# A change to a kernel

A Trainium2 kernel in raw Bass. Each change is traced through the code before it is run; then its result is given, and at the end why.

## The inputs

From the reference program:

~~~python
D_MODEL = 2048
BATCH = 1
SEQ = 512
DEPTH = 1
DEC_BATCH = 8
DEC_SEQ = 8
PAST_LEN = 512
PAGE_SIZE = 128
HEAD_DIM = 128
ATTN_HEADS = 8
DIL_GROUPS = ((128, 1), (512, 4), (2048, 16))
N_DIL = len(DIL_GROUPS)
ATTN_WIDTH = ATTN_HEADS * HEAD_DIM
QKV_WIDTH = N_DIL * ATTN_WIDTH
CHUNK = 128
GMLP_GROUPS = 8
GMLP_GROUP_DIM = 128
GMLP_WIDTH = GMLP_GROUPS * GMLP_GROUP_DIM
ROPE_THETA = 10000.0
LN_EPS = 1e-5
DN_ALPHA = float(2 * DEPTH) ** 0.25
DN_BETA = float(8 * DEPTH) ** -0.25
SPLIT_SIZES = (QKV_WIDTH, QKV_WIDTH, QKV_WIDTH, ATTN_WIDTH, GMLP_WIDTH, GMLP_WIDTH, GMLP_WIDTH, D_MODEL, D_MODEL)
SPLIT_POINTS = tuple(int(s) for s in np.cumsum(SPLIT_SIZES)[:-1])
IN_WIDTH = int(sum(SPLIT_SIZES))
kernel_name = "gated_dilated_attn_gmlp_deepnorm_step"
_drawn_inputs = setup_inputs
def setup_inputs(seed: int = 0) -> dict:
    key = jax.random.key(seed)
    ks = jax.random.split(key, 24)
    f32 = jnp.float32
    def nrm(k, shape, scale):
        return jax.random.normal(k, shape, f32) * scale
    inp = {}
    inp['x_prompt'] = nrm(ks[0], (BATCH, SEQ, D_MODEL), 1.0)
    inp['x_sample'] = nrm(ks[1], (DEC_BATCH, DEC_SEQ, D_MODEL), 1.0)
    for g, (win, _) in enumerate(DIL_GROUPS):
        keep = min(win, PAST_LEN)
        shp = (DEPTH, DEC_BATCH, keep, ATTN_HEADS, HEAD_DIM)
        inp['cache_k_w%d' % win] = nrm(ks[2 + 2 * g], shp, 1.0)
        inp['cache_v_w%d' % win] = nrm(ks[3 + 2 * g], shp, 1.0)
    inp['w_in'] = nrm(ks[8], (DEPTH, D_MODEL, IN_WIDTH), D_MODEL ** -0.5)
    inp['b_in'] = nrm(ks[9], (DEPTH, IN_WIDTH), 0.01)
    inp['w_s'] = nrm(ks[10], (DEPTH, GMLP_GROUPS, CHUNK, CHUNK), CHUNK ** -0.5)
    inp['b_s'] = 1.0 + nrm(ks[11], (DEPTH, GMLP_GROUPS, CHUNK), 0.1)
    inp['ln_v_g'] = 1.0 + nrm(ks[12], (DEPTH, GMLP_WIDTH), 0.05)
    inp['ln_v_b'] = nrm(ks[13], (DEPTH, GMLP_WIDTH), 0.02)
    inp['w_o_a'] = nrm(ks[14], (DEPTH, GMLP_WIDTH, D_MODEL), DN_BETA * GMLP_WIDTH ** -0.5)
    inp['w_o_b'] = nrm(ks[15], (DEPTH, ATTN_WIDTH, D_MODEL), DN_BETA * ATTN_WIDTH ** -0.5)
    inp['w_out'] = nrm(ks[16], (DEPTH, D_MODEL, D_MODEL), DN_BETA * D_MODEL ** -0.5)
    inp['ln_g'] = 1.0 + nrm(ks[17], (DEPTH, D_MODEL), 0.05)
    inp['ln_b'] = nrm(ks[18], (DEPTH, D_MODEL), 0.02)
    return inp
def setup_inputs(seed=0):
    import zlib
    import numpy as np
    out = dict(_drawn_inputs(seed))
    spreads = {}
    factors = {'cache_k_w128': 8.0,
     'cache_v_w128': 8.0,
     'cache_k_w512': 8.0,
     'cache_v_w512': 8.0,
     'cache_k_w2048': 8.0,
     'cache_v_w2048': 8.0,
     'b_in': 4.732,
     'b_s': 8.0,
     'ln_v_b': 2.754,
     'w_o_b': 3.869,
     'ln_b': 2.846}
    for name, (base, spread) in spreads.items():
        noise = np.random.default_rng([zlib.crc32(name.encode()), seed]).standard_normal(out[name].shape)
        drawn = base * np.exp(spread * noise) if base else spread * noise
        out[name] = __import__('jax').numpy.asarray(drawn.astype(out[name].dtype))
    for name, factor in factors.items():
        out[name] = (out[name] * factor).astype(out[name].dtype)
    return out
~~~

## The kernel

This version passes the check below. Parts that the changes do not touch are left out, as marked.

~~~python
from contextlib import ExitStack
import numpy as np
import concourse.bass as bass
from concourse import mybir
F32 = mybir.dt.float32
F32R = mybir.dt.float32r
ALU = mybir.AluOpType
ACT = mybir.ActivationFunctionType
P = 128
D = 2048
SEQ = 512
DEC_B = 8
DEC_T = 8
SAMP = DEC_B * DEC_T
TOK = SEQ + SAMP
HALF = TOK // 2
HEADS = 8
GROUPS = 3
# ... lines 19 to 30 left out
MASKED = -3.0e38
CACHED = 7 * P
NEW = GROUPS * SAMP
KEYS = 3 * P
# ... lines 35 to 51 left out
RING = 3
# ... lines 53 to 89 left out
def build(nc, x_t, x_res, near_k, ones_k, units_k, cache_v, w_in, bias_t, w_st, w8_t, b_s, ln_v_g, ln_v_b, w_o_a, w_o_b,
# ... lines 91 to 101 left out
    with ExitStack() as ctx:
        sem = lambda name: ctx.enter_context(nc.semaphore(name))
        top = 229344
        def sb(name, shape, at, dt=F32, end=top):
            assert at % 4 == 0 and at + 4 * int(np.prod(shape[1:])) <= end, (name, at)
            return nc.alloc_sbuf_tensor_at(name, list(shape), dt, offset=at)
        def row_of(at, end):
            place = [at]
            def put(name, *shape, dt=F32):
                size = -(-4 * int(np.prod(shape)) // 32) * 32
                place[0] += size
                return sb(name, (P,) + shape, place[0] - size, dt, end)
            return put
        base = 16512
        ident, bias, small = sb("ident", [P, P], base), sb("bias", [P, 136], base + 512), sb("small", [P, 32], base + 1056)
        QUAD = 4 * HK * HALF
        X1 = base + 1184
# ... lines 119 to 123 left out
        xh = [sb(f"xh{i}", [P, HK, HALF], X1 + i * QUAD, F32R) for i in range(7)]
        xl = [sb(f"xl{i}", [P, HK, HALF], X1 + (13 - i) * QUAD, F32R) for i in range(7)]
        xf = [sb(f"xf{i}", [P, HK, HALF], X1 + (13 - i) * QUAD) for i in range(7)]
        x_as = lambda i: xf[i][:]
        bufs = [sb(f"w_{n}", [P, HK, P], WT + i * 4096) for i, n in enumerate("abcde")]
        buf_a, buf_b, buf_c, buf_d, buf_e = bufs
        wph = [sb(f"wph{i}", [P, HK, P], WT + (5 + i) * 4096, F32R) for i in range(3)]
        wpl = [sb(f"wpl{i}", [P, HK, P], WT + (8 + i) * 4096, F32R) for i in range(3)]
        w_of = (buf_a, buf_c, buf_a, buf_e, buf_b, buf_c, buf_d)
        put = row_of(R, top)
        s1, s2, s3 = put("s1", HALF), put("s2", HALF), put("s3", HALF)
        stage0 = put("stage0", 2, TOK)
        xs = [sb(f"xs{i}", [P, HK, HALF], R + 3 * 1152 + 4608 + i * QUAD) for i in range(3)]
        stage = [stage0, put("stage1", 2, TOK)]
        rot = put("rot", 2, TOK)
        vsort = sb("vsort", [P, 4, P], R + 3 * 1152 + 2 * 4608)
# ... lines 140 to 142 left out
        xpre = sb("xpre", [P, HK, HALF], top - QUAD)
        raw = sb("raw", [P, RING, QB, P], WT)
        wh = sb("wh", [P, RING, QB, P], WT + RING * 2048, F32R)
        wl = sb("wl", [P, RING, QB, P], WT + 2 * RING * 2048, F32R)
        put = row_of(FREE, X2)
        HEAD_ROW = 2 * GROUPS * TOK + GROUPS * 5 * P + TOK
        qkv = put("qkv", 2, HEAD_ROW)
        qz = put("qz", TOK)
        far_1, far_2, otmp = put("far_1", 4, SAMP), put("far_2", SAMP), put("otmp", SAMP)
        psn, smask, sums = put("psn", GROUPS, SAMP), put("smask", KEYS + NEW), put("sums", P)
        GQ = GROUPS * TOK
        qT = [[qkv[:, p, g * TOK:(g + 1) * TOK] for g in range(GROUPS)] for p in range(2)]
        kT = [[qkv[:, p, GQ + g * TOK:GQ + (g + 1) * TOK] for g in range(GROUPS)] for p in range(2)]
        vN = [[qkv[:, p, 2 * GQ + g * 5 * P:2 * GQ + (g + 1) * 5 * P].rearrange("p (c d) -> p c d", c=5)
               for g in range(GROUPS)] for p in range(2)]
        zt = [qkv[:, p, HEAD_ROW - TOK:] for p in range(2)]
        put = row_of(R2, top)
        gstage = put("gstage", TOK)
        place_v = R2 + 2304
        cache = put("cache", 4, 7, P)
        vl = sb("vl", [P, 4, 7, P], place_v, F32R)
        near = put("near", DEC_B * P)
        qb = put("qb", DEC_B, DEC_T, 32)
        qu, units = put("qu", 4, DEC_T, 32), put("units", 4, DEC_T, 32)
        ones, prod = put("ones", 2, 4 * P), put("prod", 4, 2, P)
        place_s = place_v + (28 + 56) * P * 4
        vh = [put("vh0", 7, P, dt=F32R), put("vh1", 7, P, dt=F32R)]
# ... lines 170 to 178 stand in the diff
        lnvg, lnvb = sb("lnvg", [P, WIDTH], FREE + 2 * QUAD), sb("lnvb", [P, WIDTH], FREE + 2 * QUAD + 4096)
        ybh, ybl = sb("ybh", [P, HEADS, TOK], X1, F32R), sb("ybl", [P, HEADS, TOK], X1 + 2 * QUAD, F32R)
        yah, yal = sb("yah", [P, HEADS, TOK], X2, F32R), sb("yal", [P, HEADS, TOK], X2 + 2 * QUAD, F32R)
        put = row_of(R2, R)
        ostage = put("ostage", 2, TOK)
        gbuf = put("gbuf", 4, TOK)
        mtmp = put("mtmp", TOK)
        xn = sb("xn", [P, 2, 5, P], X2 + 3 * QUAD)
        rstat, rmv, shift = put("rstat", 5, KB, 6), put("rmv", 5, 2), put("shift", 5)
        gb, gbh, gbl = put("gb", 2, 16), put("gbh", 2, 16, dt=F32R), put("gbl", 2, 16, dt=F32R)
        put = row_of(R, top)
        vn = put("vn", 5, WIDTH)
        wct, bsb, w8 = put("wct", HEADS, P), put("bsb", HEADS, P), put("w8", HEADS, SAMP)
        ym = put("ym", TOK)
        tri, tri8 = put("tri", P), put("tri8", SAMP)
        vstat, vmv = put("vstat", 5, 2, 6), put("vmv", 5, 2)
        mh, ml = sb("mh", [P, KB, TOK], X1, F32R), sb("ml", [P, KB, TOK], R, F32R)
        lng, rows_gb = sb("lng", [P, D], FREE), sb("rows_gb", [5, D], FREE + 8192, F32R)
        rows_x, shift_x = sb("rows_x", [5, TOK], FREE + 16384, F32R), sb("shift_x", [P, 5, 5], FREE + 18688, F32R)
        res = sb("res", [P, 5, D], FREE + 4 * QUAD)
        acc = ctx.enter_context(nc.psum_tensor("acc", [P, 2, 1024], F32))
        turn = ctx.enter_context(nc.psum_tensor("turn", [P, 2, 512], F32))
# ... lines 201 to 210 stand in the diff
        b_in = [sem(f"b_in_{n}") for n in "abcd"]
        b_sum, b_round, b_split, b_used = sem("b_sum"), sem("b_round"), sem("b_split"), sem("b_used")
        s_copied, c_added, acted = sem("s_copied"), sem("c_added"), sem("acted")
        roped, tg_done, v_sorted = sem("roped"), sem("tg_done"), sem("v_sorted")
        item_turned, item_read = sem("item_turned"), sem("item_read")
        s_stored, v_stored, q_stored = [sem("s_stored0"), sem("s_stored1")], [sem("v_stored0"), sem("v_stored1")], sem("q_stored")
        rest_zero, pre_in, pre_round, pre_split = sem("rest_zero"), sem("pre_in"), sem("pre_round"), sem("pre_split")
        w_loaded = [sem(f"w_loaded{i}") for i in range(RING)]
        w_round, w_split, w_used = sem("w_round"), sem("w_split"), sem("w_used")
        acc_read, g_stored = sem("acc_read"), sem("g_stored")
        head_in, consts = [sem("head_in0"), sem("head_in1")], sem("consts")
# ... lines 222 to 228 stand in the diff
        v_in = [sem(f"v_in{i}") for i in range(4)]
        v_round, v_split, ps_split, pv_used = sem("v_round"), sem("v_split"), sem("ps_split"), sem("pv_used")
        biased, expd, normed = sem("biased"), sem("expd"), sem("normed")
        y_done, y_stored, vector_done = sem("y_done"), sem("y_stored"), sem("vector_done")
        yb_in, yb_round, yb_split = sem("yb_in"), sem("yb_round"), sem("yb_split")
        gate_in, g_sig = [sem(f"gate_in{i}") for i in range(4)], sem("g_sig")
        merged, b_product = sem("merged"), sem("b_product")
        vn_in, lnv_in, tg_in, mix_in, mix_ready = sem("vn_in"), sem("lnv_in"), sem("tg_in"), sem("mix_in"), sem("mix_ready")
        v_var, v_sqrt, v_norm, gv_stored = sem("v_var"), sem("v_sqrt"), sem("v_norm"), sem("gv_stored")
        mixed_out, mixed_read = sem("mixed_out"), sem("mixed_read")
        y_mixed, y_ready, ya_round, ya_split = sem("y_mixed"), sem("y_ready"), sem("ya_round"), sem("ya_split")
        m_round, m_split = sem("m_round"), sem("m_split")
        out_read_acc, out_turned, out_read = sem("out_read_acc"), sem("out_turned"), sem("out_read")
        xn_in = [sem("xn_in0"), sem("xn_in1")]
        ln_in, o_var, o_sqrt = sem("ln_in"), sem("o_var"), sem("o_sqrt")
# ... lines 244 to 361 left out
        def _(pool):
            pool.dma_start(ident[:], c_id).then_inc(tables_in, 16)
# ... lines 364 to 426 left out
            def load_queries(h):
                if h > 0:
                    pool.wait_ge(ones_sum, 8 * h)
# ... lines 430 to 432 left out
            def load_ones(h, b):
                if 8 * h + b >= 2:
                    pool.wait_ge(ones_sum, 8 * h + b - 1)
                pool.dma_start(ones[:, b % 2, :], ones_k[h, b]).then_inc(ones_in[b % 2], 16)
# ... lines 437 to 461 left out
            for dst, src in ((mask, c_mask), (smask, c_smask), (sums, c_sum)):
# ... lines 463 to 526 left out
            for n, row in enumerate((ln_b, ln_g)):
                pool.dma_start(gb[:, n, :], row.rearrange("o (p c) -> (o p) c", c=16)).then_inc(gb_in, 16)
            for n in range(2, 16):
                pool.wait_ge(out_read, 2 * n - 2)
                residual(n)
                if n == 3:
                    pool.wait_ge(gb_split, 1)
                    for row, src in enumerate((gbh[:, 0, :], gbl[:, 0, :], gbh[:, 1, :], gbh[:, 1, :], gbl[:, 1, :])):
# ... lines 535 to 548 left out
        def _(pe):
            def product(p, j, r):
# ... lines 551 to 565 left out
                for k in range(HK):
                    if is_at(p, 0) and k in ((0, 4) if j == 0 else (0,)):
                        pe.wait_ge(x_split, j + 1 + (j > 0 or k == 4))
                    for t, (w, a) in enumerate(((wph, xh), (wph, xl), (wpl, xh))):
                        done = pe.matmul(bank, w[ring][:, k, :], a[x][:, k, :],
                                         start=(j in (0, 1, 3, 5) and k == 0 and t == 0),
                                         stop=(k == HK - 1 and t == 2), skip_group_check=True)
                done.then_inc(b_used, 1)
            def turn_item(b, parts):
                for c, src in enumerate(parts):
                    rows = src.shape[-1]
                    done = pe.transpose(turn[0:rows, b, c * P:(c + 1) * P], src, ident[:])
                done.then_inc(item_turned, 1)
# ... lines 579 to 607 left out
            def quarter(q, moving, ks, p, n, first, last):
# ... lines 609 to 611 left out
                for t, (w, low) in enumerate(((wh, False), (wh, True), (wl, False))):
                    for h in range(2):
                        done = pe.matmul(accv[p][:, h, :], w[:, q % RING, n, :], moving(k, h, low),
                                         start=(first and n == 0 and t == 0),
                                         stop=(last and n == QB - 1 and t == 2))
                if n == QB - 1:
                    done.then_inc(w_used, 1)
            def x_of(k, h, low):
                return (xl if low else xh)[((A11, A21), (A12, A22))[k // HK][h]][:, k % HK, :]
            def turn_blocks(f, name, pairs_):
                n = TURN_NAMES.index(name)
                if n % 2 == 0:
# ... lines 624 to 627 left out
                    if name == ("pt", 0, 0) and not is_at(f, 1):
                        pe.wait_ge(ps_split, 3 * (f - 1))
                for cols, src, rows, width in pairs_:
                    done = pe.transpose(turn[0:width, n % 2, cols:cols + rows], src, ident[0:rows, 0:rows])
                done.then_inc(turned, 1)
            def frame(f, par):
                def bank_free(name):
                    if not (is_at(f, 1) and name == "early"):
                        pe.wait_ge(score_read, score_no(f, name) - 1)
                def early_scores():
# ... lines 638 to 640 left out
                    for b in range(DEC_B):
                        pe.matmul(scp[0:SAMP, 0:P], qz[:, SAMP * b:SAMP * b + SAMP], near[:, b * P:(b + 1) * P],
                                  start=(b == 0), stop=(b == DEC_B - 1), skip_group_check=True)
                    for g in range(GROUPS):
                        done = pe.matmul(scp[0:SAMP, SEQ + g * SAMP:SEQ + (g + 1) * SAMP], qT[par][g][:, SEQ:TOK],
                                         kT[par][g][:, SEQ:TOK], start=True, stop=True)
                    done.then_inc(scored, 1)
                def far_scores():
                    bank_free("far")
                    pe.wait_ge(ones_sum, 8 * f)
                    pe.wait_ge(units_sum, 2 * f)
                    for j in range(4):
                        pe.matmul(scp[0:SAMP, SEQ + 32 * j:SEQ + 32 * j + 32], far_1[:, j, :], sums[:, 0:32],
                                  start=True, stop=True)
                    pe.matmul(scp[0:SAMP, SEQ + P:SEQ + 2 * P], far_2[:], sums[:], start=True, stop=True
                              ).then_inc(scored, 1)
                def prompt_scores(i):
                    bank_free(("qk", i))
                    cols = slice(i * P, (i + 1) * P)
                    pe.matmul(scp[:, 0:SEQ], qT[par][0][:, cols], kT[par][0][:, 0:SEQ], start=True, stop=True)
                    for g in (1, 2):
                        done = pe.matmul(scp[:, SEQ + (g - 1) * P:SEQ + g * P], qT[par][g][:, cols],
                                         kT[par][g][:, cols], start=True, stop=True)
                    done.then_inc(scored, 1)
                def prompt_out(i):
                    bank_free(("pv", i))
                    pe.wait_ge(turn_read, turn_no(f, ("pt", i, 1)))
                    for n in range(6):
                        g, tile = (0, n) if n < 4 else (n - 3, i)
                        done = pe.matmul(scp[:, 0:P], vN[par][g][:, tile, :], pt[:, n * P:(n + 1) * P],
                                         start=(n == 0), stop=(n == 5))
                    done.then_inc(scored, 1)
                def cached_out(b):
                    if b == 0:
                        bank_free("cached_pv")
# ... lines 676 to 686 stand in the diff
                    for g in range(GROUPS):
# ... lines 688 to 695 stand in the diff
                    nb = gate_block(f, u // 4)
                    if n == 0 and u % 4 == 0:
                        if is_at(f, 1) and u < 8:
                            pe.wait_ge(c_added, 4 * PAIRS_ALL)
                            pe.wait_ge(pre_split, 1)
                        else:
                            pe.wait_ge(acc_read, nb - 1)
                    quarter(QUARTERS * (f - 1) + u, x_of, range(QB * (u % 4), QB * (u % 4) + QB), (u // 4) % 2, n,
                            u % 4 == 0, u % 4 == 3)
                    for s in range(STEPS):
                        if part_of(f, s) != part:
                            continue
                        if s == SLOT_EARLY:
                            early_scores()
                        if s == SLOT_FAR:
# ... lines 711 to 723 left out
                        if s == SLOT_PTS:
                            pe.wait_ge(normed, 5 * f)
                            turn_blocks(f, ("pts", 0), [(n_ * SAMP, ss[0:SAMP, n_ * P:(n_ + 1) * P], SAMP, P)
                                                        for n_ in range(3)])
                            turn_blocks(f, ("pts", 1), [(g * SAMP, ss[0:SAMP, KEYS + g * SAMP:KEYS + (g + 1) * SAMP],
# ... lines 729 to 735 left out
            def mix(g):
                if g == 0:
                    pe.wait_ge(v_norm, 5)
                    pe.wait_ge(mix_ready, 2)
                    pe.wait_ge(score_read, N_SC * HEADS)
                else:
                    pe.wait_ge(mixed_read, g)
                for c in range(4):
                    pe.matmul(scp[:, c * P:(c + 1) * P], vn[:, c, g * P:(g + 1) * P], wct[:, g, :],
                              start=True, stop=True)
                pe.matmul(scp[:, SEQ:SEQ + SAMP], vn[0:SAMP, 4, g * P:(g + 1) * P], w8[0:SAMP, g, :],
                          start=True, stop=True).then_inc(mixed_out, 1)
            def y_of(hi, lo):
                return lambda k, h, low: (lo if low else hi)[:, k, h * HALF:(h + 1) * HALF]
            def branch_block(q0, n, done, hi, lo, split):
                for v in range(2):
                    if v == 0 and q0 == Q_B and n < 2:
                        pe.wait_ge(acc_read, 2 * KB - 1 + n)
                    elif v == 0:
                        pe.wait_ge(merged, done + n - 1)
                    for i in range(QB):
                        if n == 0:
                            pe.wait_ge(split, QB * v + i + 1)
                        quarter(q0 + 2 * n + v, y_of(hi, lo), range(QB * v, QB * v + QB), n % 2, i,
# ... lines 760 to 768 left out
            def out_turn(n):
# ... lines 770 to 773 left out
                for c in range(4):
                    done = pe.transpose(turn[:, 0, c * P:(c + 1) * P], src[:, c * P:(c + 1) * P], ident[:])
                done.then_inc(out_turned, 1)
                pe.transpose(turn[0:SAMP, 1, 0:P], src[:, SEQ:TOK], ident[:]).then_inc(out_turned, 1)
# ... lines 778 to 789 left out
            for c in range(5):
                done = pe.transpose(scp[0:5, c * P:c * P + tile_rows(c)], shift_x[0:tile_rows(c), c, :].bitcast(F32),
                                    ident[0:tile_rows(c), 0:tile_rows(c)])
            done.then_inc(x_turned, 1)
            pe.wait_ge(x_rows, 1)
            pe.wait_ge(ln_in, 32)
            for n in range(10):
                c, rows, bank = n // 2, tile_rows(n // 2), (acc[:, 0, :], acc[:, 1, :], scp)[n % 3]
                if n >= 3:
                    pe.wait_ge(o_norm, n - 2)
                for i in range(2):
                    at = (n % 2) * (D // 2) + i * 512
                    done = pe.matmul(bank[0:rows, i * 512:(i + 1) * 512], rows_x[:, c * P:c * P + rows],
                                     rows_gb[:, at:at + 512], start=True, stop=True)
                done.then_inc(o_ranked, 1)
        @block.scalar
        def _(act):
            copy = lambda out, src: nc.scalar.activation(out, src, ACT.Copy)
            def round_product(p, j, r):
# ... lines 809 to 814 left out
                copy(wph[(r + j) % 3][:], w_of[j][:]).then_inc(b_round, 1)
            act.wait_ge(x_in[0], 16)
            copy(xh[A11][:, 0:4, :], xs[0][:, 0:4, :]).then_inc(x_round, 1)
            act.wait_ge(x_in[1], 16)
            copy(xh[A11][:, 4:8, :], xs[0][:, 4:8, :]).then_inc(x_round, 1)
            round_product(0, 0, 0)
            act.wait_ge(x_in[2], 16)
            copy(xh[A12][:], xs[1][:]).then_inc(x_round, 1)
            round_product(0, 1, 0)
            def round_operand(j):
                i = OPERAND[j]
                act.wait_ge(x_sum, {S2: 2, S1: 1, S3: 4, A22: 1, S4: 3}[i])
                copy(xh[i][:], x_as(i)).then_inc(x_round, 1)
            def evict(n, b, out, src):
                act.wait_ge(item_turned, n + 1)
                copy(out, src).then_inc(item_read, 1)
# ... lines 831 to 864 left out
            def pair(p, f, k, r, par, prev):
                b1, b2 = [bias[:, ds(c // P if isinstance(c, int) else pair_cols(0, k)[n] // P + f, 1)]
                          for n, c in enumerate(pair_cols(f, k))]
                last = is_at(f, 7) and k == HEAD_PAIRS - 1
                def put(out, j, sign, b, added):
                    act.wait_ge(b_used, PRODUCTS * p + j)
                    if not (isinstance(added, int) and added <= 0):
                        act.wait_ge(c_added, added)
                    nc.scalar.activation(out[:], bank_x, ACT.Identity, bias=b, scale=sign).then_inc(s_copied, 1)
# ... lines 874 to 891 left out
            copy(xh[A21][:], xpre[:]).then_inc(pre_round, 1)
            def rounded(q):
# ... lines 894 to 898 left out
                copy(wh[:, q % RING, :, :], raw[:, q % RING, :, :]).then_inc(w_round, 1)
# ... lines 900 to 908 left out
                    act.wait_ge(g_stored, 16 * n)
                else:
                    act.wait_ge(b_used, PRODUCTS * PAIRS_ALL)
                nc.scalar.activation(gstage[:].rearrange("p (h c) -> p h c", h=2), accv[p], ACT.Identity,
                                     bias=bias[:, ds(COL_GA // P + n, 1)]).then_inc(acc_read, 1)
            def frame(f, par):
                def turn_out(name):
                    n = TURN_NAMES.index(name)
                    bank = n % 2
                    act.wait_ge(turned, turn_no(f, name))
                    if name[0] == "pt":
                        i, half = name[1:]
                        if half == 0 and i > 0:
                            act.wait_ge(scored, signal_no(f, ("pv", i - 1)))
                        out, src = ((pt[:, 0:4 * P], turn[:, bank, :]) if half == 0
# ... lines 924 to 933 stand in the diff
                    copy(out, src).then_inc(turn_read, 1)
                def round_values(b):
                    slot = b % 4
                    act.wait_ge(v_in[slot], 16 * (2 * (f - 1) + b // 4 + 1))
                    if b == 0:
                        act.wait_ge(turned, turn_no(f, ("pt", 3, 1)))
                    elif b == 1:
                        act.wait_ge(scored, signal_no(f, ("pv", 3)))
                    else:
                        act.wait_ge(pv_used, 8 * (f - 1) + b - 1)
                    copy(vh[b % 2][:], cache[:, slot, :, :]).then_inc(v_round, 1)
                for part in range(PARTS):
                    u, n = divmod(part, QB)
                    q = QUARTERS * (f - 1) + u
                    if n == 0:
# ... lines 949 to 951 left out
                    for s in range(STEPS):
                        if part_of(f, s) != part:
                            continue
                        for at, name in TURNS:
                            if at == s - 1:
# ... lines 957 to 963 left out
                        if s == SLOT_FAR + 1:
                            act.wait_ge(biased, 5 * f)
                            nc.scalar.activation(ss[0:SAMP], ss[0:SAMP], ACT.Exp, bias=small[0:SAMP, 4:5],
# ... lines 967 to 992 left out
            def round_ya(g):
                act.wait_ge(y_ready, g + 1)
                copy(yah[:, g, :], ym[:]).then_inc(ya_round, 1)
# ... lines 996 to 1000 left out
            for t in range(32):
# ... lines 1002 to 1005 left out
                elif n > 0:
                    act.wait_ge(merged, 16 + n)
                    copy(mh[:, n - 1, :], m[:, n - 1, :]).then_inc(m_round, 1)
# ... lines 1009 to 1016 left out
            for n in range(16):
                for u in range(4):
# ... lines 1019 to 1021 left out
                    if n == 0 and u == 0:
                        act.wait_ge(merged, 32)
                        copy(mh[:, 15, :], m[:, 15, :]).then_inc(m_round, 1)
                    if u == 0 and n > 0:
                        read_out(n - 1)
                    if n == 2 and u == 1:
                        act.wait_ge(gb_in, 32)
                        copy(gbh[:], gb[:]).then_inc(gb_round, 1)
# ... lines 1030 to 1033 left out
            copy(rows_x[:], scp[0:5, 0:TOK]).then_inc(x_rows, 1)
        @block.vector
        def _(dve):
# ... lines 1037 to 1048 left out
            def low(out, src, hi):
                return v.tensor_tensor(out, src, hi.bitcast(F32), ALU.subtract)
            def split_product(p, j, r):
                dve.wait_ge(b_round, PRODUCTS * p + j + 1)
                ring = (r + j) % 3
                low(wpl[ring][:], w_of[j][:], wph[ring][:]).then_inc(b_split, 1)
            def sum_1(p):
# ... lines 1056 to 1059 left out
                v.tensor_tensor(buf_e[:], buf_a[:], buf_b[:], ALU.add).then_inc(b_sum, 1)
            def sum_3(p):
                dve.wait_ge(b_in[3], 16 * (p + 1))
                dve.wait_ge(b_sum, 4 * p + 1)
                v.tensor_tensor(buf_b[:], buf_b[:], buf_d[:], ALU.add).then_inc(b_sum, 1)
            def sum_2(p):
                dve.wait_ge(b_split, PRODUCTS * p + 1)
                dve.wait_ge(b_sum, 4 * p + 2)
                v.tensor_tensor(buf_a[:], buf_a[:], buf_b[:], ALU.add).then_inc(b_sum, 1)
            def sum_4(p):
                dve.wait_ge(b_split, PRODUCTS * p + 2)
                dve.wait_ge(b_sum, 4 * p + 3)
                v.tensor_tensor(buf_c[:], buf_c[:], buf_a[:], ALU.add).then_inc(b_sum, 1)
            for piece in range(2):
                dve.wait_ge(x_round, piece + 1)
                ks = slice(4 * piece, 4 * piece + 4)
                low(xl[A11][:, ks, :], xs[0][:, ks, :], xh[A11][:, ks, :]).then_inc(x_split, 1)
            split_product(0, 0, 0)
            dve.wait_ge(x_round, 3)
            low(xl[A12][:], xs[1][:], xh[A12][:]).then_inc(x_split, 1)
# ... lines 1080 to 1089 left out
            v.tensor_tensor(x_as(S4), xs[1][:], x_as(S2), ALU.add).then_inc(x_sum, 1)
            v.tensor_tensor(x_as(S3), xs[0][:], xs[2][:], ALU.subtract).then_inc(x_sum, 1)
            dve.wait_ge(x_sum, 4)
            def split_operand(j):
                i = OPERAND[j]
                dve.wait_ge(x_round, j + 2)
                low(xl[i][:], x_as(i), xh[i][:]).then_inc(x_split, 1)
            def add(p, par, n, w, s, col, half, used, copied):
                dve.wait_ge(b_used, used)
                dve.wait_ge(s_copied, copied)
                v.tensor_tensor(stage[par][:, col, half * HALF:(half + 1) * HALF], w, s[:], ALU.add).then_inc(c_added, 1)
            def add_12(p, par):
                add(p, par, 4, bank_w, s2, 1, 0, PRODUCTS * p + 7, 4 * p + 2)
            def after(j, p, prev, par):
# ... lines 1104 to 1107 left out
                if kind == "qk":
                    done = 4 * (GROUPS * f + g)
                    if j == 1:
                        dve.wait_ge(c_added, 4 * p)
                        if not (is_at(f, 0) and g == 0):
                            dve.wait_ge(roped, done)
# ... lines 1114 to 1116 left out
                    if j == 3:
                        dve.wait_ge(roped, done + 2)
                        v.tensor_tensor(st[:], st[:], two(cos, whole), ALU.mult).then_inc(roped, 1)
                    if j == 4:
                        dve.wait_ge(roped, done + 3)
                        v.tensor_tensor(st[:], st[:], rot[:], ALU.add).then_inc(roped, 1)
# ... lines 1123 to 1146 left out
            def pair(p, f, k, r, par, prev):
                last = is_at(f, 7) and k == HEAD_PAIRS - 1
                for j in range(PRODUCTS):
                    if is_at(p, 0) and j < 5:
                        split_operand(j + 2)
                    if j == 5:
                        add(p, par, 2, bank_w, s3, 1, 1, PRODUCTS * p + 4, 4 * p + 3)
# ... lines 1154 to 1163 left out
                    if j == 2:
                        stage_free(f, k)
                        add(p, par, 1, bank_y, s1, 0, 0, PRODUCTS * p + 2, 4 * p + 1)
# ... lines 1167 to 1170 left out
                    if j == 6:
                        add(p, par, 3, bank_z, s1, 0, 1, PRODUCTS * p + 6, 4 * p + 4)
# ... lines 1173 to 1183 left out
            low(xl[A21][:], xpre[:], xh[A21][:]).then_inc(pre_split, 1)
            def split(q):
# ... lines 1186 to 1188 left out
                low(wl[:, q % RING, :, :], raw[:, q % RING, :, :], wh[:, q % RING, :, :]).then_inc(w_split, 1)
# ... lines 1190 to 1194 left out
            def frame(f, par):
                def spread_queries(par_, landed):
                    dve.wait_ge(head_in[par_], landed)
                    v.tensor_copy(qz[:].rearrange("p (b c) -> p b c", c=SAMP + DEC_T)[:, :, 0:DEC_T],
                                  qT[par_][0][:, SEQ:TOK].rearrange("p (b t) -> p b t", b=DEC_B)).then_inc(q_spread, 1)
                def far_ones(h, b):
# ... lines 1201 to 1205 left out
                    if 8 * h + b > 0:
                        dve.wait_ge(ones_sum, 8 * h + b)
                    keys = ones[:, b % 2, :].rearrange("p (j o x) -> p j o x", j=4, o=1).broadcast_to([P, 4, 2, P])
                    rows = qb[:, b, :, :].rearrange("p t d -> p (t d)").rearrange("p (o u x) -> p o u x", o=1, u=2)
                    links.then(v.tensor_tensor(prod[:], keys, rows.broadcast_to([P, 4, 2, P]), ALU.mult))
                    v.tensor_reduce(far_1[:, :, DEC_T * b:DEC_T * b + DEC_T],
                                    prod[:].rearrange("p j u (c d) -> p j (u c) d", d=32),
                                    mybir.AxisListType.X, ALU.add).then_inc(ones_sum, 1)
                def far_units(h, half):
# ... lines 1215 to 1218 left out
                    v.tensor_reduce(far_2[:, 32 * half:32 * half + 32], qu[:].rearrange("p b t d -> p (b t) d"),
                                    mybir.AxisListType.X, ALU.add).then_inc(units_sum, 1)
# ... lines 1221 to 1226 left out
                def masked(out, scores, add_, top_):
                    return v.tensor_tensor_reduce(out, scores, add_, SCALE, MASKED, ALU.add, ALU.max, top_)
                for part in range(PARTS):
                    u, n = divmod(part, QB)
                    if n == 0:
                        ahead(QUARTERS * (f - 1) + u)
                    if f == 1 and part == 1:
                        after(3, PAIRS_ALL, ("uz", HEADS - 1, None), 0)
                        v.memset(qz[:], 0.0).then_inc(zeroed, 1)
                    if f == 1 and part == 9:
                        dve.wait_ge(zeroed, 1)
                        spread_queries(0, 64)
                        for b in range(2):
                            far_ones(0, b)
                    for s in range(STEPS):
                        if part_of(f, s) != part:
# ... lines 1243 to 1249 stand in the diff
                        for half in range(2):
                            if s == SLOT_UNITS[half]:
                                far_units(f - 1, half)
                        if s == SLOT_EARLY + 1:
                            if f == 1:
# ... lines 1255 to 1260 stand in the diff
                                   small[0:SAMP, 2:3]).then_inc(score_read, 1)
                        for i in range(4):
                            if s == slot_qk(i) + 1:
                                c0 = 8 + 8 * (i % 2)
                                if i > 1:
                                    dve.wait_ge(turned, turn_no(f, ("pt", i - 2, 1)))
                                dve.wait_ge(scored, signal_no(f, ("qk", i)))
                                links.mark(masked(sc[i % 2][:, 0:SEQ], scp[:, 0:SEQ], mask[:, (3 - i) * P:(7 - i) * P],
                                                  small[:, c0:c0 + 1]))
                                masked(sc[i % 2][:, SEQ:], scp[:, SEQ:SEQ + 2 * P], mask[:, 7 * P:],
                                       small[:, c0 + 1:c0 + 2]).then_inc(score_read, 1)
                                links.wait()
                                dve.wait_ge(score_read, score_no(f, ("qk", i)))
                                links.then(v.tensor_tensor(small[:, c0 + 2:c0 + 3], small[:, c0:c0 + 1],
                                                           small[:, c0 + 1:c0 + 2], ALU.max))
# ... lines 1276 to 1278 left out
                                normalise(sc[i % 2][:], P, 12 + 8 * (i % 2))
                            if s == slot_pv(i) + 1:
                                dve.wait_ge(scored, signal_no(f, ("pv", i)))
                                cols = slice(i * P, (i + 1) * P)
                                v.tensor_tensor(zt[par][:, cols], scp[:, 0:P], zt[par][:, cols], ALU.mult
                                                ).then_inc(score_read, 1)
                        if s == SLOT_FAR + 1:
                            dve.wait_ge(scored, signal_no(f, "far"))
                            masked(ss[0:SAMP, P:KEYS], scp[0:SAMP, SEQ:SEQ + 2 * P], smask[0:SAMP, P:KEYS],
                                   small[0:SAMP, 1:2]).then_inc(score_read, 1)
                            links.wait()
                            dve.wait_ge(score_read, score_no(f, "far"))
                            links.then(v.tensor_reduce(small[0:SAMP, 3:4], small[0:SAMP, 0:3],
                                                       mybir.AxisListType.X, ALU.max))
                            negate(SAMP, 4)
# ... lines 1294 to 1313 stand in the diff
                                low(vl[:, b % 4, :, :], cache[:, b % 4, :, :], vh[b % 2][:]).then_inc(v_split, 1)
                        if s == 37 and f < HEADS:
                            dve.wait_ge(scored, signal_no(f, "early"))
                            spread_queries(1 - par, 64 * (f // 2 + 1))
                        if s == 39:
                            dve.wait_ge(scored, signal_no(f, "sample_out"))
                            links.then(v.tensor_copy(otmp[:], scp[:, SEQ:SEQ + SAMP]))
                            v.tensor_tensor(otmp[:], otmp[:], scp[:, 0:SAMP], ALU.add).then_inc(score_read, 1)
                            dve.wait_ge(score_read, score_no(f, "sample_out"))
                            v.tensor_tensor(zt[par][:, SEQ:TOK], otmp[:], zt[par][:, SEQ:TOK], ALU.mult).then_inc(y_done, 1)
            frames(frame)
            def split_yb(h0, h1, src):
                dve.wait_ge(yb_round, h1)
                low(ybl[:, h0:h1, :], src, ybh[:, h0:h1, :]).then_inc(yb_split, h1 - h0)
            def statistics_v(c):
# ... lines 1329 to 1331 left out
            def normalise_v(c):
# ... lines 1333 to 1336 left out
                v.scalar_tensor_tensor(out=t, in0=t, scalar=vmv[0:rows, c, 1:2], in1=lnvb[0:rows, :],
                                       op0=ALU.mult, op1=ALU.add).then_inc(v_norm, 1)
            def mixed(g):
# ... lines 1340 to 1343 left out
                v.tensor_tensor(ym[:, 0:SEQ].rearrange("p (r c i) -> p r c i", r=4, c=4),
                                scp[:, 0:SEQ].rearrange("p (c r i) -> p r c i", c=4, r=4),
                                bs.rearrange("p o (i r) -> p r o i", r=4).broadcast_to([P, 4, 4, 32]),
                                ALU.add).then_inc(y_mixed, 1)
                v.tensor_tensor(ym[:, SEQ:TOK].rearrange("p (b t) -> p b t", b=DEC_B),
                                scp[:, SEQ:SEQ + SAMP].rearrange("p (b t) -> p b t", b=DEC_B),
                                bs[:, :, 0:DEC_T].broadcast_to([P, DEC_B, DEC_T]), ALU.add).then_inc(mixed_read, 1)
# ... lines 1351 to 1355 left out
            def split_ya(g):
                dve.wait_ge(ya_round, g + 1)
                low(yal[:, g, :], ym[:], yah[:, g, :]).then_inc(ya_split, 1)
            def merge(q0, n, count):
                dve.wait_ge(g_sig, count + n + 1)
                dve.wait_ge(w_used, q0 + 2 * n + 2)
                prod = accv[n % 2]
                g2 = gbuf[:, n % 4, :].rearrange("p (h c) -> p h c", h=2)
                if count == 0:
                    v.tensor_tensor(m[:, n, :].rearrange("p (h c) -> p h c", h=2), prod, g2,
                                    ALU.mult).then_inc(merged, 1)
                else:
                    v.tensor_tensor(mtmp[:].rearrange("p (h c) -> p h c", h=2), prod, g2,
                                    ALU.mult).then_inc(b_product, 1)
                    dve.wait_ge(b_product, n + 1)
                    v.tensor_tensor(m[:, n, :], m[:, n, :], mtmp[:], ALU.add).then_inc(merged, 1)
            def split_m(n):
                dve.wait_ge(m_round, n + 1)
                low(ml[:, n, :], m[:, n, :], mh[:, n, :]).then_inc(m_split, 1)
            for t in range(32):
# ... lines 1376 to 1388 left out
                if t == 7:
# ... lines 1390 to 1394 left out
                    v.tensor_scalar(vmv[:, :, 1], vmv[:, :, 1], LN_EPS, None, ALU.add).then_inc(v_var, 1)
# ... lines 1396 to 1419 left out
            def residual(n):
                dve.wait_ge(xn_in[n % 2], 16 * (n // 2 + 1))
                for part, (rows, c0, c1) in enumerate(((P, 0, 4), (SAMP, 4, 5))):
                    dve.wait_ge(out_turned, 2 * n + part + 1)
                    v.scalar_tensor_tensor(out=res[0:rows, c0:c1, n * P:(n + 1) * P], in0=xn[0:rows, n % 2, c0:c1, :],
                                           scalar=ALPHA, in1=turn[0:rows, part, 0:(c1 - c0) * P]
                                           .rearrange("p (c d) -> p c d", d=P),
                                           op0=ALU.mult, op1=ALU.add).then_inc(out_read, 1)
# ... lines 1428 to 1441 left out
            for n in range(16):
                for u in range(4):
# ... lines 1444 to 1455 left out
                    if n == 2 and u == 1:
                        dve.wait_ge(gb_round, 1)
                        low(gbl[:], gb[:], gbh[:]).then_inc(gb_split, 1)
# ... lines 1459 to 1467 left out
            v.tensor_scalar(rmv[:, :, 1], rmv[:, :, 1], LN_EPS, None, ALU.add).then_inc(o_var, 1)
# ... lines 1469 to 1476 left out
            low(shift_x[:, :, 3], shift[:], shift_x[:, :, 2]).then_inc(o_shift, 1)
            gain(15)
            dve.wait_ge(o_gained, 2 * KB)
            for n in range(10):
# ... lines 1481 to 1483 left out
                v.scalar_tensor_tensor(out=t, in0=t, scalar=rmv[0:rows, c, 1:2],
                                       in1=(acc[0:rows, 0, :], acc[0:rows, 1, :], scp[0:rows, :])[n % 3],
                                       op0=ALU.mult, op1=ALU.add).then_inc(o_norm, 1)
def tables():
    i, r = np.meshgrid(np.arange(P), np.arange(4), indexing="ij")
    prompt = (4 * i + r).T.reshape(-1)
    sample = PAST + np.tile(np.arange(DEC_T), DEC_B)
# ... lines 1491 to 1498 left out
    mask = np.where(np.concatenate(strip, 1), 0.0, MASKED).astype(np.float32)
    t = np.tile(np.arange(DEC_T), DEC_B)[:, None]
    b = np.repeat(np.arange(DEC_B), DEC_T)[:, None]
# ... lines 1502 to 1505 left out
    smask = np.zeros((P, KEYS + NEW), np.float32)
    smask[:SAMP] = np.where(np.concatenate(seen, 1), 0.0, MASKED)
    at = np.arange(P) % 32 * 4 + np.arange(P) // 32
    tri = (at[:, None] <= at[None, :]).astype(np.float32)
    tri8 = ((b == b.T) & (t <= t.T)).astype(np.float32)
    return (np.concatenate([cos, cos], 0), np.concatenate([sin, -sin], 0), mask, smask, tri, tri8,
            np.eye(P, dtype=np.float32), np.tile(np.eye(32, dtype=np.float32), (4, 4)))
def laid_out(x):
# ... lines 1514 to 1526 left out
    two = x["cache_k_w2048"][0].reshape(2, 4, 32, 2, DEC_T, HEADS, 4, 32)[:, :, :, 0]
# ... lines 1528 to 1531 left out
    at = np.arange(P) % 32 * 4 + np.arange(P) // 32
    w_s = x["w_s"][0]
    w_st = w_s[:, at][:, :, at].transpose(2, 0, 1)
# ... lines 1535 to 1541 left out
def kernel(**inputs):
# ... lines 1543 to 1551 left out
    c = [given("const_" + n, a) for n, a in zip(("cos", "sin", "mask", "smask", "tri", "tri8", "id", "sum"), tables())]
# ... lines 1553 to 1559 left out
    out = [y[:SEQ][back].reshape(1, SEQ, D), y[SEQ:SEQ + SAMP].reshape(DEC_B, DEC_T, D)]
    for g, keep in enumerate(_KEEPS):
        out += [t[:SEQ][back][SEQ - keep:, g].reshape(1, 1, keep, HEADS, P) for t in (k, v)]
    for g in range(GROUPS):
        out += [t[SEQ:SEQ + SAMP, g].reshape(1, DEC_B, DEC_T, HEADS, P) for t in (k, v)]
    out.append(got["out_gv"].reshape(1, DEC_B, DEC_T, WIDTH))
    return tuple(np.ascontiguousarray(a) for a in out)
~~~

## The check

Each version is built for the chip and then run in the instruction-level simulator with its race detector on. The run must end, and the outputs must be finite and agree with the reference within bounds. A version can fail by a data race, a semaphore race, a deadlock, NaN or inf, wrong values, a read of memory that it has not written, or a refusal by the build. The simulator fills memory that was never written with NaN and refuses most reads of bytes that still belong to an earlier tile.

## Change 1, to the kernel above

~~~diff
--- before.py
+++ after.py
@@ -170,9 +170,10 @@
         pt = sb("pt", [P, 6 * P], place_s + CACHED * 4)
         place_m = place_s + 2 * CACHED * 4
         sc = [sb("sc0", [P, 6 * P], place_s), sb("sc1", [P, 6 * P], place_m + 4 * (KEYS + NEW))]
-        ss, psl = put("ss", KEYS + NEW), put("psl", 7 * SAMP + 4, dt=F32R)
-        osm = sb("osm", [DEC_T, 8 * P], place_m)
-        psh, mask = put("psh", 7 * SAMP + 4, dt=F32R), put("mask", 9 * P)
+        ss, ps = put("ss", KEYS + NEW), put("ps", 7 * 2 * SAMP + 16, dt=F32R)
+        osm = sb("osm", [2 * DEC_T, 8 * P], place_m)
+        mask = put("mask", 9 * P)
+        fold = sb("fold", [2 * DEC_T, DEC_T], base + 1184 - 32)
         m = sb("m", [P, KB, TOK], FREE)
         yb_raw = sb("yb_raw", [P, HEADS - 1, TOK], FREE)
         tg = sb("tg", [P, HEADS, TOK], FREE + 4 * QUAD)
@@ -201,10 +202,11 @@
         scp = ctx.enter_context(nc.psum_tensor("scp", [P, 1024], F32))
         accv = [acc[:, p, :].rearrange("p (h c) -> p h c", h=2)[:, :, 0:HALF] for p in range(2)]
         bank_x, bank_y, bank_w, bank_z = (accv[0][:, 0, :], accv[0][:, 1, :], accv[1][:, 0, :], accv[1][:, 1, :])
-        by_unit = lambda t: t[:, SAMP:SAMP + 136].rearrange("p (u w) -> p u w", w=68)[:, :, 0:SAMP].rearrange(
-            "p u (b x) -> p u b x", x=8)[:, :, :, 0:4]
-        by_class = lambda t: t[:, 3 * SAMP:3 * SAMP + 260].rearrange("p (c w) -> p c w", w=65)[:, :, 0:SAMP].rearrange(
-            "p c (k x) -> p c k x", x=4)[:, :, :, 0]
+        by_batch = lambda low: ps[:, 0:P].rearrange("p (b x) -> p b x", x=16)[:, :, 8 * low:8 * low + 8]
+        by_unit = lambda low: ps[:, P + 8 * low:P + 8 * low + 264].rearrange("p (u w) -> p u w", w=132)[:, :, 0:P].rearrange(
+            "p u (b x) -> p u b x", x=16)[:, :, :, 0:4]
+        by_class = lambda low: ps[:, 3 * P + 8 * low:3 * P + 8 * low + 516].rearrange("p (c w) -> p c w", w=129)[
+            :, :, 0:P].rearrange("p c (b k x) -> p c b k x", k=4, x=4)[:, :, :, 0:2, 0]
         x_in = [sem(f"x_in{i}") for i in range(5)]
         x_sum, x_round, x_split = sem("x_sum"), sem("x_round"), sem("x_split")
         tables_in, rope_in = sem("tables_in"), sem("rope_in")
@@ -222,7 +224,7 @@
         near_in, q_in = sem("near_in"), sem("q_in")
         ones_in, units_in = [sem("ones_in0"), sem("ones_in1")], sem("units_in")
         ones_sum, units_sum, far_ready = sem("ones_sum"), sem("units_sum"), sem("far_ready")
-        ps_round, ps_zero = sem("ps_round"), sem("ps_zero")
+        ps_round = sem("ps_round")
         q_spread, zeroed = sem("q_spread"), sem("zeroed")
         turned, turn_read = sem("turned"), sem("turn_read")
         scored, score_read = sem("scored"), sem("score_read")
@@ -676,11 +678,10 @@
                         pe.wait_ge(ps_split, 3 * f)
                     pe.wait_ge(v_split, 8 * (f - 1) + b + 1)
                     for n in range(7):
-                        hi, lo = vh[b % 2][:, n, :], vl[:, b % 4, n, :]
-                        at = n * SAMP + DEC_T * b
-                        for t, (p, val) in enumerate(((psh, hi), (psh, lo), (psl, hi))):
-                            done = pe.matmul(scp[0:DEC_T, b * P:(b + 1) * P], p[:, at:at + DEC_T], val,
-                                             start=(n == 0 and t == 0), stop=(n == 6 and t == 2))
+                        at = 2 * (n * SAMP + DEC_T * b)
+                        for t, val in enumerate((vh[b % 2][:, n, :], vl[:, b % 4, n, :])):
+                            done = pe.matmul(scp[0:2 * DEC_T, b * P:(b + 1) * P], ps[:, at:at + 2 * DEC_T], val,
+                                             start=(n == 0 and t == 0), stop=(n == 6 and t == 1))
                     done.then_inc(pv_used, 1)
                 def sample_out():
                     bank_free("sample_out")
@@ -688,8 +689,8 @@
                         pe.matmul(scp[:, SEQ:SEQ + SAMP], vN[par][g][0:SAMP, 4, :], psn[0:SAMP, g, :],
                                   start=(g == 0), stop=(g == GROUPS - 1))
                     for b in range(DEC_B):
-                        done = pe.transpose(scp[:, DEC_T * b:DEC_T * (b + 1)], osm[:, b * P:(b + 1) * P],
-                                            ident[0:DEC_T, 0:DEC_T])
+                        done = pe.matmul(scp[:, DEC_T * b:DEC_T * (b + 1)], osm[:, b * P:(b + 1) * P], fold[:],
+                                         start=True, stop=True)
                     done.then_inc(scored, 1)
                 for part in range(PARTS):
                     u, n = divmod(part, QB)
@@ -924,10 +925,10 @@
                                     else (pt[:, 4 * P:6 * P], turn[:, bank, 0:2 * P]))
                     elif name == ("pts", 0):
                         probs = turn[:, bank, :]
-                        copy(psh[:, 0:SAMP], probs[:, 0:SAMP]).then_inc(ps_round, 1)
-                        copy(by_class(psh), probs[:, SAMP:2 * SAMP].rearrange("p (k c) -> p c k", c=4)
+                        copy(by_batch(0), probs[:, 0:SAMP].rearrange("p (b t) -> p b t", t=8)).then_inc(ps_round, 1)
+                        copy(by_class(0), probs[:, SAMP:2 * SAMP].rearrange("p (b k c) -> p c b k", k=2, c=4)
                              ).then_inc(ps_round, 1)
-                        out = by_unit(psh)
+                        out = by_unit(0)
                         src = probs[:, 2 * SAMP:3 * SAMP].rearrange("p (b u r) -> p u b r", u=2, r=4)
                     else:
                         out, src = psn[0:SAMP], turn[0:SAMP, bank, 0:NEW].rearrange("p (n c) -> p n c", n=GROUPS)
@@ -1243,7 +1244,7 @@
                             continue
                         if s == 38:
                             dve.wait_ge(pv_used, 8 * f)
-                            v.tensor_copy(osm[:], scp[0:DEC_T, :]).then_inc(score_read, 1)
+                            v.tensor_copy(osm[:], scp[0:2 * DEC_T, :]).then_inc(score_read, 1)
                         for b in range(DEC_B):
                             if s == SLOT_ONES[b] and not (b < 2 and f == HEADS):
                                 far_ones(f - 1 + (b < 2), b)
@@ -1255,6 +1256,8 @@
                                 dve.wait_ge(consts, 48)
                                 for n_ in range(2):
                                     dve.wait_ge(v_stored[n_], 16 * (VA_PAIRS + (2 - n_) * HEADS))
+                                v.tensor_tensor(fold[:], ident[0:2 * DEC_T, 0:DEC_T], ident[0:2 * DEC_T, DEC_T:2 * DEC_T],
+                                                ALU.add).then_inc(zeroed, 1)
                             dve.wait_ge(scored, signal_no(f, "early"))
                             links.mark(masked(ss[0:SAMP, 0:P], scp[0:SAMP, 0:P], smask[0:SAMP, 0:P], small[0:SAMP, 0:1]))
                             masked(ss[0:SAMP, KEYS:], scp[0:SAMP, SEQ:SEQ + NEW], smask[0:SAMP, KEYS:],
@@ -1294,20 +1297,19 @@
                         if s == SLOT_FAR + 3:
                             dve.wait_ge(expd, 5 * f)
                             dve.wait_ge(turned, turn_no(f, ("pt", 3, 1)))
-                            v.memset(psh[:].bitcast(F32), 0.0).then_inc(zeroed, 1)
+                            v.memset(ps[:].bitcast(F32), 0.0).then_inc(zeroed, 1)
                             normalise(ss[0:SAMP], SAMP, 5)
-                            v.memset(psl[:].bitcast(F32), 0.0).then_inc(ps_zero, 1)
                         if s == SLOT_PTS + 1:
                             b0 = TURN_NAMES.index(("pts", 0)) % 2
                             dve.wait_ge(turn_read, turn_no(f, ("pts", 1)))
                             dve.wait_ge(ps_round, 2 * f)
-                            dve.wait_ge(ps_zero, f)
                             probs = turn[:, b0, :]
-                            low(psl[:, 0:SAMP], probs[:, 0:SAMP], psh[:, 0:SAMP]).then_inc(ps_split, 1)
-                            low(by_class(psl), probs[:, SAMP:2 * SAMP].rearrange("p (k c) -> p c k", c=4),
-                                by_class(psh)).then_inc(ps_split, 1)
-                            low(by_unit(psl), probs[:, 2 * SAMP:3 * SAMP].rearrange("p (b u r) -> p u b r", u=2, r=4),
-                                by_unit(psh)).then_inc(ps_split, 1)
+                            low(by_batch(1), probs[:, 0:SAMP].rearrange("p (b t) -> p b t", t=8),
+                                by_batch(0)).then_inc(ps_split, 1)
+                            low(by_class(1), probs[:, SAMP:2 * SAMP].rearrange("p (b k c) -> p c b k", k=2, c=4),
+                                by_class(0)).then_inc(ps_split, 1)
+                            low(by_unit(1), probs[:, 2 * SAMP:3 * SAMP].rearrange("p (b u r) -> p u b r", u=2, r=4),
+                                by_unit(0)).then_inc(ps_split, 1)
                         for b in range(DEC_B):
                             if s == SLOT_VS[b]:
                                 dve.wait_ge(v_round, 8 * (f - 1) + b + 1)
~~~

### Trace

**Step 1. Hunks in order.**
- Allocation: `psl` and `psh` (452 floats each) become one `ps` of 912 F32R. `osm` grows to 16 partitions. `fold` [16, 8] is placed at `base + 1152`.
- Views: `by_batch(low)`, `by_unit(low)` and `by_class(low)` over `ps`.
- Semaphores: `ps_zero` goes.
- `cached_out`: three matmuls per `n` become two, with a 16-column stationary and output `scp[0:16, ...]`.
- `sample_out`: eight transposes become eight matmuls against `fold`.
- ScalarE: the high parts go through the new views.
- VectorE at s == 38: `osm` is copied from 16 partitions.
- VectorE at `SLOT_EARLY + 1`, f == 1: `fold` is written, with an increment of `zeroed`.
- VectorE at `SLOT_FAR + 3` and `SLOT_PTS + 1`: one memset, and low parts through the new views.

**Step 2. Bytes.** The row before `ss` holds 84 blocks of 512 bytes after `place_v`: cache 28, near 8, qb 16, qu 8, units 8, ones 8, prod 8. So `vh0` starts at `place_s`, `vh1` at +3584, and `ss` at `place_m`, 2304 bytes long. Old `psl` and `psh` were 1808 bytes each, rounded to 1824, so 3648 together. New `ps` is 912·4 = 3648, already a multiple of 32. It covers `place_m` +2304 to +5952, and `mask` starts at +5952 as before. Space is unchanged.

**Step 3. Tile 0 of `ps`.** `at = 2 * (n * SAMP + DEC_T * b)`, so tile n starts at 128n and batch b at 16b inside it. `by_batch(0)` gives columns 16b+t and `by_batch(1)` gives 16b+8+t. For b=0, 3, 7 the highs start at 0, 48, 112, each inside the 16 columns the matmul reads.

**Step 4. Units.** The old column was 64+68u+8b+r, i.e. offset 8b+4u+r in tile 1+u. The new one is 128+132u+8·low+16b+r, i.e. offset 16b+8·low+4u+r in tile 1+u. The last low element is 136+132+112+3 = 383, the end of tile 2. The query index 4u+r is kept.

**Step 5. Classes.** The old offset in tile 3+c was c+4k with k = 0..15, so k = 2b+k'. The new column is 384+8·low+129c+16b+4k', offset 16b+8·low+4k'+c. The source `(b k c)` with k=2, c=4 reads 8b+4k'+c, the same element. The slice end is 392+516 = 908, within 912. Is the extra axis legal? The view has three free dims (c, b, k), as many as `by_unit` needs (u, b, r); source strides 1, 8, 4 also make three. VectorE's two-tensor layout takes three 3-D patterns, and `by_unit` already fills three free dims in the passing version.

**Step 6. The product.** Rows 0..7 of `scp[0:16, b*P:...]` get high probabilities times (hi + lo) values, and rows 8..15 get low probabilities times the same. Over n = 0..6, `start` is at n=0, t=0 and `stop` at n=6, t=1, so 14 matmuls form one group. The lo·lo term is a new tiny addition toward the exact product. Groups for successive b are closed before the next opens, so the bit clearing a start causes (the Trainium skill, PSUM: the whole bank in the quadrants written) harms no open sum.

**Step 7. Folding.** `fold = ident[0:16, 0:8] + ident[0:16, 8:16]` has ones at i=j and i=j+8. `matmul(out, osm[:, b*P:(b+1)*P], fold[:])` is lhsT.T @ rhs: [128, 16] by [16, 8]. It gives osm[t] + osm[t+8] per column t, the transpose plus the hi/lo sum. Both operands are F32, start at partition 0 and lie in SBUF. The `psn` group is in bank 1 and these outputs in bank 0. All 1024 columns of 16 rows were written by the eight groups, so `osm` holds no unwritten value.

**Step 8. Where `fold` lives.** `small` is [P, 32] at `base + 1056`, ending at `base + 1184`. `fold` takes the last 32 bytes, columns 24..31 of `small`. Is any of these in use? Printed uses are 0:6 for the sample rows, `c0` = 8 or 16 up to `c0 + 2` = 18, and `normalise` at 12 or 20. The lines around `negate` and `normalise` are partly left out, and none printed reaches 24. `X1` begins exactly where `fold` ends.

**Step 9. `fold` written and read.** Is `ident` loaded when VectorE reads it? The `v_stored` waits just above follow the stored value items; those items were transposed by TensorE with `ident`, so the load precedes that chain. The TensorE wait on `tables_in` itself is left out. For the reader, the early `masked(...).then_inc(score_read, 1)` follows the write on VectorE, and `bank_free("sample_out")` waits for a later count. Does a later increment cover an earlier VectorE instruction? In the "qk" pair the first `masked` reads `scp[:, 0:SEQ]` with only a `links` mark, and TensorE overwrites it after the second one's `score_read`. The Trainium skill, PSUM page, calls the VectorE queue strict FIFO, though that speaks of issue. This pairing shows the code already depends on the order.

**Step 10. Extra count on `zeroed`.** Increments are now qz, fold, then one per frame. The printed wait is `dve.wait_ge(zeroed, 1)` at part 9 of frame 1; qz's memset at part 1 is the first. The early scores read `qz` after that spread, so the fold increment is later. A left-out wait on `zeroed`, if there is one, would be met one increment sooner, never later, so no hang arises. All increments come from VectorE.

**Step 11. Is the memset ordered without `ps_zero`?** The memset precedes `normalise(ss...)`, TensorE's "pts" blocks wait `normed, 5 * f`, ScalarE waits `turned`, and VectorE waits `turn_read` for ("pts", 1) and `ps_round, 2 * f` before the low parts. The old `psl` memset stood after `normalise` and needed its own semaphore; the new one stands inside the chain `psh` used.

**Step 12. Overlays.** `sc1` covers +2304 to +5376. The memset waits `turned` of ("pt", 3, 1), the last reader of `sc1`. `osm` covers +0 to +4096, over `ss` and the first 1792 bytes of `ps`; its write waits `pv_used, 8 * f`, and those matmuls are the last readers of `ps` and follow `ps_split, 3 * f`. Rows 8..15 of `ss` are now also overwritten, but the "pts" transposes are finished, and the next frame's three `masked` writes refill columns 0:128, 128:384 and 384:576. The `osm` readers signal "sample_out", awaited at s == 39 before the next frame.

**Step 13. Low beside high.** Low writes and high reads interleave but share no element, and the three regions 0..127, 128..383 and 384..895 are disjoint. Zeros between them come from the memset of all 912.

**Step 14. Weighing.** No fault was found. The riskiest access is `fold` inside `small`, closed as far as printed by column use ending at about 20; next is the memset, ordered by `normed`. The forecast is that the version passes.

Verdict before the run: it passes the check (chance of passing: 87 in 100).

### Result

The version passed the check. It also gave the right result on a Trainium2 chip.

## Why change 1 passed

A near version failed with a data race:

~~~text
RaceCondition: Single-core race (core 0)
WRITE(prod_119) without proper synchronization with prior op WRITE(osm_120) which is DVE instruction #1000, but this WRITE is only synchronized with DVE instructions through #997.
Prior Instruction I-21679 : DVE TensorCopy wait:S[ones_sum]>=9 out=[dt.float32@osm_120_set:[[1024, 16], [1, 1024]]] in=[dt.float32@scp_set:[[1024, 16], [1, 1024]]]  update:S[score_read]++1
[cut]
~~~

From that version to this one:

~~~diff
--- before.py
+++ after.py
@@ -165,7 +165,5 @@
         qb = put("qb", DEC_B, DEC_T, 32)
         qu, units = put("qu", 4, DEC_T, 32), put("units", 4, DEC_T, 32)
-        ones = put("ones", 2, 4 * P)
-        place_prod = place_v + (28 + 8 + 16 + 8 + 8 + 8) * P * 4
-        prod, osm = put("prod", 4, 2, P), sb("osm", [2 * DEC_T, 8 * P], place_prod)
+        ones, prod = put("ones", 2, 4 * P), put("prod", 4, 2, P)
         place_s = place_v + (28 + 56) * P * 4
         vh = [put("vh0", 7, P, dt=F32R), put("vh1", 7, P, dt=F32R)]
@@ -174,4 +172,5 @@
         sc = [sb("sc0", [P, 6 * P], place_s), sb("sc1", [P, 6 * P], place_m + 4 * (KEYS + NEW))]
         ss, ps = put("ss", KEYS + NEW), put("ps", 7 * 2 * SAMP + 16, dt=F32R)
+        osm = sb("osm", [2 * DEC_T, 8 * P], place_m)
         mask = put("mask", 9 * P)
         fold = sb("fold", [2 * DEC_T, DEC_T], base + 1184 - 32)
@@ -1246,5 +1245,4 @@
                         if s == 38:
                             dve.wait_ge(pv_used, 8 * f)
-                            dve.wait_ge(ones_sum, 8 * f + (1 if f < HEADS else 0))
                             v.tensor_copy(osm[:], scp[0:2 * DEC_T, :]).then_inc(score_read, 1)
                         for b in range(DEC_B):
~~~

The easiest place to break is the memory under `osm`. It lies at `place_m`, now on 16 partitions: bytes +0 to +4096, over `ss` (2304 bytes), 1792 bytes of `ps`, and part of `sc1`. Before the copy, VectorE passes `dve.wait_ge(pv_used, 8 * f)`, so the matmuls that read `ps` are done. After it, TensorE reads `osm` in `sample_out` behind `bank_free("sample_out")`. VectorE then waits for `signal_no(f, "sample_out")` at `s == 39`, before the next frame rewrites `ss`, `sc1` or `ps`.

The near version put `osm` at `place_prod`, on exactly the 4096 bytes of `prod`. Its extra wait, `dve.wait_ge(ones_sum, 8 * f + (1 if f < HEADS else 0))`, is the printed `S[ones_sum]>=9` at f == 1, and covers only the product work before the copy. The `prod` write that followed, likely `far_ones(1, 1)`, has one printed wait, on `ones_sum`; the lines before it are left out. Nothing made it wait for the copy, DVE #1000; it was synchronized only through #997.

The message shows the rule: two VectorE writes to the same bytes need a wait that covers the first or an explicit drain between them; queue order is not enough. This version moves `osm` to `place_m` and leaves `prod` on its own bytes, so the shared placement that made the conflict is gone; the extra `ones_sum` wait goes with it. The near version on a chip: not run.

The trace in hindsight. The forecast was right. Step 12 decided it: it tied the `osm` write to `pv_used, 8 * f` before and to the "sample_out" wait at `s == 39` after, the order the near version lacked for `prod`. It did not mention that `osm` also covers +2304 to +4096 of `sc1`; the same wait closes that.



Step 8 rested partly on left-out `negate` and `normalise` lines, step 9 on the unseen `tables_in` wait and on `v_stored` following a transpose, and step 10 on unseen waits for `zeroed`. The simulator pass settles that no race or unwritten read arose there on its run; the chip result adds that the values were right in that run.

To carry over. When a scratch tile overlays another tile that the same VectorE queue writes, find the semaphore wait after the first write (here through its TensorE reader) that precedes the next write of those bytes; a wait that covers only earlier work is not enough.
